# A change to a kernel

A Trainium2 kernel in Tile for eight cores. Each change is traced through the code before it is run; then its result is given, and at the end why.

## The inputs

From the reference program:

~~~python
D_MODEL = 2048
BATCH = 1
SEQ = 256
DEPTH = 1
CHUNK = 64
EPS = 1e-6
A_WIDTH = D_MODEL
A_GROUPS = 8
A_GROUP_W = A_WIDTH // A_GROUPS
A_BLOCK = 128
B_HEAD_DIM = 128
B_HEADS = D_MODEL // B_HEAD_DIM
KV_LATENT = D_MODEL // 4
IDX_HEADS = D_MODEL // 128
IDX_DIM = 64
TOPK_MAX = 256
Q_BLOCK = 128
D_FF = ((8 * D_MODEL + 3 * 256 - 1) // (3 * 256)) * 256
SPLIT_SIZES = (2 * A_WIDTH, B_HEADS * B_HEAD_DIM, KV_LATENT, IDX_HEADS * IDX_DIM, IDX_DIM, IDX_HEADS, 2 * D_MODEL)
N_IN = 2 * A_WIDTH + B_HEADS * B_HEAD_DIM + KV_LATENT + IDX_HEADS * IDX_DIM + IDX_DIM + IDX_HEADS + 2 * D_MODEL
kernel_name = "hybrid_gmlp_dsa_block"
_first_inputs = setup_float32
_narrow_inputs = setup_float32
~~~

The reference program's inputs, by name, type and shape, before any split over the cores:

~~~text
x: bfloat16 [1, 256, 2048]
norm1_g: bfloat16 [1, 2048]
w_in: bfloat16 [1, 2048, 11856]
a_ln_g: bfloat16 [1, 2048]
a_ln_b: bfloat16 [1, 2048]
a_w_s: bfloat16 [1, 8, 128, 128]
a_b_s: bfloat16 [1, 8, 128]
kv_norm_g: bfloat16 [1, 512]
w_uk: bfloat16 [1, 512, 16, 128]
w_uv: bfloat16 [1, 512, 16, 128]
w_oa: bfloat16 [1, 2048, 2048]
w_ob: bfloat16 [1, 2048, 2048]
w_out: bfloat16 [1, 2048, 2048]
norm2_g: bfloat16 [1, 2048]
w_ff_gate: bfloat16 [1, 2048, 5632]
w_ff_up: bfloat16 [1, 2048, 5632]
w_ff_down: bfloat16 [1, 5632, 2048]
final_g: bfloat16 [2048]
~~~

## The kernel

This version passes the check below. Parts that the changes do not touch are left out, as marked.

~~~python
import numpy as np
import concourse.bass as bass
import concourse.tile as tile
from concourse import mybir
BF = mybir.dt.bfloat16
F32 = mybir.dt.float32
ACT = mybir.ActivationFunctionType
ALU = mybir.AluOpType
AX = mybir.AxisListType
PEE = mybir.EngineType.PE
PLE = mybir.EngineType.Pool
SPE = mybir.EngineType.SP
C8 = ("core_a", "core_b", "hbm")
NEG = -1.0e30
GONE = -3.0e38
G = [list(range(8))]
EPS = 1e-6
def input_shard_spec():
    return {
        "a_ln_g": (None, C8),
        "a_ln_b": (None, C8),
        "a_w_s": (None, C8, None, None),
# ... lines 23 to 43 left out
    key = np.arange(256) // 64
# ... lines 45 to 49 left out
def kernel(tc, ins, outs):
# ... lines 51 to 61 left out
    ):
        ea = ap.tile([128, 2, 2048], BF, name="ea")
        eb = ap.tile([128, 2, 8, 256], BF, name="eb")
        ec = ap.tile([128, 2, 8, 256], BF, name="ec")
        ed = ap.tile([128, 2, 8, 256], BF, name="ed")
        qi = cp.tile([128, 8, 32], F32, name="qi")
        kT = cp.tile([128, 8, 32], F32, name="kT")
        cT = cp.tile([128, 8, 128], BF, name="cT")
        vsa = cp.tile([128, 8, 2, 2], F32, name="vsa")
        bias = cp.tile([128, 2, 256], BF, name="bias")
        s_all9 = cp.tile([128, 9, 4], F32, name="s_all")
        hst9 = cp.tile([128, 9, 2], F32, name="hst")
        s_all, hst = s_all9[:, 0:8], hst9[:, 0:8]
        css = cp.tile([128, 8, 1], F32, name="css")
        pk_all = cp.tile([80, 8, 32], F32, name="pk_all")
        c_part = cp.tile([128, 4, 2, 128], BF, name="c_part")
# ... lines 78 to 81 left out
def _body(tc, nc, ins, out, cc, cp, wp, ap, tp, pp, shared, c_part, s_all9, hst9, t_d, adm_d):
    V, S, PE, GP, SY = nc.vector, nc.scalar, nc.tensor, nc.gpsimd, nc.sync
    ea, eb, ec, ed, qi, kT, cT, vsa, bias, hst, s_all, css, pk_all = shared
    c_all = ec[:, 0].rearrange("p r t -> p (r t)")[:, 0:1024].rearrange("p (r t) -> p r t", r=8)
    x = ins["x"]
    wv = ins["w_in"][0].rearrange("(k p) n -> p k n", p=128)
    SYNC = mybir.DependencyInfo(mybir.DependencyClass.Sync, mybir.DependencyReason.DATA)
    sems = list(cc.sems)
    def exch(dst, src, pat, kind="repeat", **kw):
        sem = sems.pop(0)
        kw[kind] = pat
        inc = cc.remote_dma_broadcast_einops(dst, src, remote_sem=sem, **kw)
        cc.wait_inc(sem, inc, acquire=[dst])
    def gather(dst, src):
        exch(dst, src, "R p t -> S p R t")
    paced = []
    pace = [4]
    gate_on = None
    SCALE = 128.0 ** -0.5
    def ld(out, in_):
        d = SY.dma_start(out=out, in_=in_)
        if len(paced) >= pace[0]:
            tc.add_manual_dep(d.ins, paced[-pace[0]].ins.name, SYNC, reason="pace")
        elif gate_on is not None:
            tc.add_manual_dep(d.ins, gate_on.ins.name, SYNC, reason="behind the exchange")
        paced.append(d)
    w_g = wp.tile([128, 16, 704], BF, name="w_g")
    w_up = wp.tile([128, 16, 704], BF, name="w_up")
    xn = w_up[:].rearrange("p k n -> p (k n)")[:, 0:4096].rearrange("p (a d) -> p a d", a=2)
    xr = x[0].rearrange("(a p) d -> p a d", p=128)
    tblb = cp.tile([128, 256], BF, name="tblb")
    identb = tblb[:, 0:128]
    g1n = cp.tile([16, 128], BF, name="g1n")
    w_v = wp.tile([128, 16, 256], BF, name="w_v", tag="wbig", bufs=5)
    def x_chunk(c):
        SY.dma_start(out=xn[:, :, c * 512 : (c + 1) * 512], in_=xr[:, :, c * 512 : (c + 1) * 512])
    x_chunk(0)
    S.dma_start(out=g1n[:], in_=ins["norm1_g"][0].rearrange("(k p) -> k p", p=128))
    SY.dma_start(out=tblb[:], in_=t_d[:, :])
# ... lines 121 to 128 left out
    tiny = cp.tile([128, 1], F32, name="tiny")
    V.memset(tiny[:], 0.0)
    S.activation(out=tiny[:], in_=tiny[:], func=ACT.Gelu_apprx_tanh)
    pid = SY.partition_id()
    vpid = V.partition_id()
    w_kw = wp.tile([128, 2, 80], BF, name="w_kw")
    w_qi = wp.tile([128, 16, 128], BF, name="w_qi", tag="t4", bufs=2)
    w_ck = wp.tile([128, 2, 512], BF, name="w_ck", tag="t4", bufs=2)
    def halves(t, src, n=4):
        w = t.shape[1] // n
        for i in range(n):
            ld(t[:, i * w : (i + 1) * w, :], src[:, i * w : (i + 1) * w])
    def big(name):
        return wp.tile([128, 16, 256], BF, name=name, tag="wbig", bufs=5)
    def wbig(name, off):
        t = big(name)
        halves(t, wv[:, :, bass.ds(pid * 256 + off, 256)])
        return t
    def wsq(name, key):
        t = big(name)
        halves(t, ins[key][0].rearrange("(k p) n -> p k n", p=128))
        return t
    for c in range(4):
        ld(w_v[:, c * 4 : c * 4 + 4, :], wv[:, c * 4 : c * 4 + 4, bass.ds(pid * 256 + 2048, 256)])
        if c == 0:
            x_chunk(3)
    halves(w_qi, wv[:, :, bass.ds(pid * 128 + 6656, 128)])
    ld(w_kw[:], wv[:, bass.ds(pid * 2, 2), slice(7680, 7760)])
    ld(w_ck[:], wv[:, bass.ds(pid * 2, 2), slice(6144, 6656)])
    w_q = big("w_q")
    small = cp.tile([8, 128], BF, name="small")
    wsn = cp.tile([128, 128], BF, name="wsn")
    adm = cp.tile([32, 256], F32, name="adm_s")
    lng = cp.tile([128, 256], BF, name="lng")
    lnb = cp.tile([128, 256], BF, name="lnb")
    bs = cp.tile([128, 128], BF, name="bs")
    for c in range(4):
        ld(w_q[:, c * 4 : c * 4 + 4, :], wv[:, c * 4 : c * 4 + 4, bass.ds(pid * 256 + 4096, 256)])
        if c == 0:
            SY.dma_start(out=small[0:4, :], in_=ins["kv_norm_g"][0].rearrange("(a p) -> a p", p=128))
        elif c == 1:
            SY.dma_start(out=small[4:6, :], in_=ins["norm2_g"][0].rearrange("(a p) -> a p", p=128))
        elif c == 2:
            SY.dma_start(out=wsn[:], in_=ins["a_w_s"][0, 0])
        else:
            SY.dma_start(out=adm[:], in_=adm_d[bass.ds(pid, 1), :, :].rearrange("a p k -> (a p) k"))
    identf_t = cp.tile([128, 224], F32, name="identf")
    identf = identf_t[:, 0:128]
    esel = identf_t[:, 128:160]
    hmask = identf_t[:, 160:224].rearrange("p (r h) -> p r h", r=4)
    onesf = cp.tile([128, 128], F32, name="onesf")
    V.memset(onesf[:], 1.0)
    onesw = cp.tile([128, 128], BF, name="onesw")
    V.memset(onesw[:], 1.0)
    onesb = onesw[:, 0:1]
    mhalf = cp.tile([128, 4], F32, name="mhalf")
    V.memset(mhalf[:], -0.5)
    GP.tensor_copy(out=identf_t[:], in_=tblb[:, 0:224])
    def acc(shape, name):
        return pp.tile(shape, F32, name=name, tag="acc", bufs=4)
    def ptr(shape, name, dt=BF):
        return pp.tile(shape, dt, name=name, tag="tr", bufs=2)
    def psm(shape, name, dt=F32):
        return pp.tile(shape, dt, name=name, tag="sm", bufs=2)
    def t1k(shape, name, dt=F32):
        return tp.tile(shape, dt, name=name, tag="t1k", bufs=6)
    def rsqrt_mean(dst, src):
        GP.tensor_tensor(out=dst, in0=src, in1=mhalf[:, 0 : src.shape[-1]], op=ALU.pow)
    def rsqrt(dst, src, scale):
        n = src.shape[-1]
        t = tp.tile([src.shape[0], n], F32, name="rs_t")
        V.tensor_scalar(out=t[:], in0=src, scalar1=scale, scalar2=EPS, op0=ALU.mult, op1=ALU.add)
        GP.tensor_tensor(out=dst, in0=t[:], in1=mhalf[0 : src.shape[0], 0:n], op=ALU.pow)
    def bcast_d(nat, on_act=False):
        d = t1k([128, 2, 128], "bc_d")
        for a in range(2):
            if on_act:
                S.activation(out=d[:, a, :], in_=identf, func=ACT.Copy, scale=nat[:, a : a + 1])
            else:
                V.tensor_scalar(out=d[:, a, :], in0=identf, scalar1=nat[:, a : a + 1], scalar2=None, op0=ALU.mult)
        return d
    def bcast_hl(nat):
        hi = tp.tile([128, 2], BF, name="bc_h")
        V.tensor_copy(out=hi[:], in_=nat[:])
        hl = tp.tile([128, 2, 2], F32, name="bc_hl")
        V.tensor_copy(out=hl[:, 0], in_=hi[:])
        V.tensor_tensor(out=hl[:, 1], in0=nat[:], in1=hi[:], op=ALU.subtract)
        d = t1k([128, 2, 2, 128], "bc_e", BF)
        for i in range(2):
            for a in range(2):
                V.tensor_scalar(out=d[:, i, a, :], in0=identb, scalar1=hl[:, i, a : a + 1], scalar2=None, op0=ALU.mult)
        return d
    def bcast_hl_mm(d, name, on_act=False):
        ps = psm([128, 2, 128], "bc_ps")
        for i in range(2):
            PE.matmul(ps[:].rearrange("p a t -> p (a t)"), onesw[:], d[:, i].rearrange("p a t -> p (a t)"), start=(i == 0), stop=(i == 1))
        r = cp.tile([128, 2, 128], F32, name=name)
        (S.copy if on_act else V.tensor_copy)(out=r[:], in_=ps[:])
        return r
    def bcast_mm(d, name, on_act=False):
        ps = psm([128, 2, 128], "bc_ps")
        PE.matmul(ps[:].rearrange("p a t -> p (a t)"), onesf[:], d[:].rearrange("p a t -> p (a t)"), start=True, stop=True)
        r = cp.tile([128, 2, 128], F32, name=name)
        (S.copy if on_act else V.tensor_copy)(out=r[:], in_=ps[:])
        return r
    pwarm = acc([128, 512], "pwarm")
    def warm(n):
        for _ in range(n):
            PE.matmul(pwarm[:], zeros[:, 0:128], zeros, start=True, stop=True)
    warm(5)
    PE.matmul(pwarm[:, 0:256], zeros[:, 0:128], zeros[:, 0:256], start=True, stop=True)
    pg1 = ptr([128, 16], "pg1")
    PE.transpose(pg1[:], g1n[:], identb[0:16, 0:16])
    g1f = cp.tile([128, 16], F32, name="g1f")
    V.tensor_copy(out=g1f[:], in_=pg1[:])
    xh = ap.tile([128, 16, 256], BF, name="xh")
    xl = eb[:].rearrange("p a r t -> p (a r) t")
    junk = tp.tile([128, 256], BF, name="junk", bufs=1)
    pq = acc([128, 256], "pq")
    pqv = pq[:].rearrange("p (s a t) -> p s a t", s=8, a=2)
    def qi_mm(src, k, start, stop):
        PE.matmul(pqv, w_qi[:, k, :], src[:, k, :].rearrange("p (a s t) -> p s a t", a=2, s=8), start=start, stop=stop)
    vg = cp.tile([128, 2, 256], F32, name="vg", tag="C2", bufs=1)
    vst = cp.tile([128, 2, 2], F32, name="vst")
    ss = cp.tile([128, 2], F32, name="ss")
    rsx = cp.tile([128, 2], F32, name="rsx")
    pts = []
    pvs = [acc([128, 256], "pv") for _ in range(2)]
    def lo(k):
        V.scalar_tensor_tensor(out=xl[:, k, :], in0=pts[k // 4][:, k % 4, :], scalar=g1f[:, k : k + 1], in1=xh[:, k, :], op0=ALU.mult, op1=ALU.subtract)
    def v_mm(c):
        for tt in range(2):
            for k in range(c * 4, c * 4 + 4):
                PE.matmul(pvs[tt][:], xh[:, k, tt * 128 : (tt + 1) * 128], w_v[:, k, :], start=(k == 0), stop=(k == 15))
# ... lines 263 to 281 left out
    for tt in range(2):
        S.activation(out=ed[:, 0].rearrange("p r t -> p (r t)"), in_=xn[:, tt, :], func=ACT.Square, accum_out=ss[:, tt : tt + 1])
    rs_t = tp.tile([128, 2], F32, name="rs_t")
    V.tensor_scalar(out=rs_t[:], in0=ss[:], scalar1=1.0 / 2048, scalar2=EPS, op0=ALU.mult, op1=ALU.add)
    rsqrt_mean(rsx[:], rs_t[:])
    xc = tp.tile([128, 2, 2, 256], BF, name="xc", tag="gu")
    V.tensor_copy(out=xc[:, 0], in_=xh[:, bass.ds(vpid * 2, 2), :])
    V.tensor_copy(out=xc[:, 1], in_=xl[:, bass.ds(vpid * 2, 2), :])
# ... lines 290 to 310 left out
    for tt in range(2):
        S.activation(out=vg[:, tt, :], in_=pvs[tt][:], func=ACT.Gelu_apprx_tanh, scale=rsx[:, tt : tt + 1], accum_out=vst[:, 0, tt : tt + 1])
    for tt in range(2):
        S.activation(out=ed[:, 0, 0, :], in_=vg[:, tt, :], func=ACT.Square, accum_out=vst[:, 1, tt : tt + 1])
    kT_own = cp.tile([128, 32], F32, name="kT_own")
    V.tensor_reduce(out=kT_own[0:64, :], in_=pk_all[0:64].rearrange("p r t -> p t r"), axis=AX.X, op=ALU.add)
    k_copy = V.tensor_copy(out=kT_own[64:128, :], in_=kT_own[0:64, :])
    qi_own = t1k([128, 8, 32], "qi_own")
    V.tensor_copy(out=qi_own[:].rearrange("p s t -> p (s t)"), in_=pq[:])
# ... lines 320 to 323 left out
    wix = cp.tile([16, 4, 32], F32, name="wix")
    V.tensor_reduce(out=wix[:, 0, :], in_=pk_all[64:80].rearrange("p r t -> p t r"), axis=AX.X, op=ALU.add)
    V.tensor_copy(out=wix[:, 1:4, :], in_=wix[:, 0:1, :].to_broadcast([16, 3, 32]))
    xo = cp.tile([128, 2, 256], BF, name="xo")
    V.tensor_copy(out=xo[:], in_=xn[:, :, bass.ds(vpid * 256, 256)])
    qT = cp.tile([128, 2, 256], BF, name="qT")
    pqq = acc([128, 2, 256], "pqq")
    def q_mm(n, ks):
        for k in ks:
            PE.matmul(pqq[:, n, :], w_q[:, k, n * 128 : (n + 1) * 128], xh[:, k, :], start=(k == 0), stop=(k == 15))
    q_mm(0, range(16))
    rxf = rxb[:].rearrange("p a t -> p (a t)")
    nsr = cp.tile([128, 2], F32, name="nsr")
    V.tensor_scalar(out=nsr[:], in0=rsx[:], scalar1=-SCALE, scalar2=None, op0=ALU.mult)
    psr = cp.tile([128, 2], F32, name="psr")
    V.tensor_scalar(out=psr[:], in0=rsx[:], scalar1=SCALE, scalar2=None, op0=ALU.mult)
    rxc = cp.tile([128, 128], F32, name="rxc")
    V.tensor_copy(out=rxc[:], in_=rxf[:, bass.ds((vpid % 2) * 128, 128)])
    gt = [cp.tile([128, 2, 256], BF, name=f"g{nm}") for nm in "ab"]
    pgt = [None, None]
    def gate_mm(i, n, ks=range(16)):
        if n == 0 and ks[0] == 0:
            pgt[i] = acc([128, 2, 256], "pg")
        w = (w_ga, w_gb)[i]
        for k in ks:
            PE.matmul(pgt[i][:, n, :], w[:, k, n * 128 : (n + 1) * 128], xh[:, k, :], start=(k == 0), stop=(k == 15))
    def gate_act(i):
        gs = tp.tile([128, 2, 256], F32, name="gu")
        V.tensor_tensor(out=gs[:], in0=pgt[i][:], in1=rxf.unsqueeze(1).to_broadcast([128, 2, 256]), op=ALU.mult)
        th = tp.tile([128, 2, 256], BF, name="th", bufs=1)
        S.activation(out=th[:], in_=gs[:], func=ACT.Tanh, scale=0.5)
        V.tensor_scalar(out=gt[i][:], in0=th[:], scalar1=0.5, scalar2=0.5, op0=ALU.mult, op1=ALU.add)
    psm_w = psm([128, 16], "psm_w")
    PE.matmul(psm_w[:], wix[:].rearrange("p r t -> p (r t)"), identf[0:16, 0:16], start=True, stop=True)
    kTs = cp.tile([128, 2, 8, 16], F32, name="kTs")
    V.tensor_tensor(
# ... lines 360 to 364 left out
    wm = cp.tile([128, 4, 16], F32, name="wm")
    V.tensor_tensor(out=wm[:], in0=hmask, in1=psm_w[:].unsqueeze(1).to_broadcast([128, 4, 16]), op=ALU.mult)
    wrt = cp.tile([128, 4], F32, name="wrt")
    V.tensor_reduce(out=wrt[:], in_=wm[:], axis=AX.X, op=ALU.add)
    pws = ptr([128, 128], "pws")
    PE.transpose(pws[:], wsn[:], identb)
    psml = ptr([128, 8], "psml")
    PE.transpose(psml[:, 0:6], small[0:6, :], identb[0:6, 0:6])
    wsT = cp.tile([128, 128], BF, name="wsT")
    S.copy(out=wsT[:], in_=pws[:])
    GP.memset(wsT[64:128, 0:64], 0.0)
    kvg = cp.tile([128, 6], F32, name="kvg")
    S.copy(out=kvg[:], in_=psml[:, 0:6])
    rl = None
    for hh2 in range(2):
        for half in range(2):
            pl = (acc if rl is None or hh2 == 0 else psm)([128, 256], "pl")
            pr = slice(hh2 * 64, (hh2 + 1) * 64)
            PE.matmul(pl[:], qi[pr, half * 4 : (half + 1) * 4, :].rearrange("p r t -> p (r t)"), kTs[pr].rearrange("p a r t -> p (a r t)"), start=True, stop=True)
            rt = half * 2 + hh2
            if rt == 3:
                pcr = ptr([128, 128], "pcr", F32)
                for r in range(8):
                    PE.matmul(pcr[:], identb, c_all[:, r, :], start=(r == 0), stop=(r == 7))
                c_own = cp.tile([128, 128], BF, name="c_own")
                c_done = V.tensor_tensor(out=c_own[:], in0=pcr[:], in1=rxc[:], op=ALU.mult)
                gather(cT[:], c_own[:])
            rn = tp.tile([128, 256], F32, name="rl", bufs=2)
            if rl is None:
                V.tensor_scalar(out=rn[:], in0=pl[:], scalar1=0.0, scalar2=wrt[:, rt : rt + 1], op0=ALU.max, op1=ALU.mult)
            else:
                re_ = t1k([128, 256], "re_")
                S.activation(out=re_[:], in_=pl[:], func=ACT.Relu)
                V.scalar_tensor_tensor(out=rn[:], in0=re_[:], scalar=wrt[:, rt : rt + 1], in1=rl[:], op0=ALU.mult, op1=ALU.add)
            rl = rn
    w_u = big("w_u")
    uw = wv[:, :, bass.ds(pid * 256, 256)]
    gate_on = pk_copy
    paced.clear()
    halves(w_u[:, 0:8, :], uw[:, 0:8], 2)
    gate_on = k_copy
    paced.clear()
    halves(w_u[:, 8:16, :], uw[:, 8:16], 2)
    w_uk = wp.tile([128, 4, 2, 128], BF, name="w_uk")
    ld(w_uk[:], ins["w_uk"][0].rearrange("(k p) h d -> p k h d", p=128))
    w_uv = wp.tile([128, 4, 256], BF, name="w_uv")
    SY.dma_start(out=lng[:], in_=ins["a_ln_g"][0:1, :].to_broadcast([128, 256]))
    ld(w_uv[:], ins["w_uv"][0].rearrange("(k p) h d -> p k (h d)", p=128))
    SY.dma_start(out=lnb[:], in_=ins["a_ln_b"][0:1, :].to_broadcast([128, 256]))
    w_ga = big("w_ga")
    gav = wv[:, :, bass.ds(pid * 256 + 7760, 256)]
    SY.dma_start(out=bs[:], in_=ins["a_b_s"][0, 0:1, :].to_broadcast([128, 128]))
    gate_on = c_done
    paced.clear()
    halves(w_ga, gav)
    w_gb = wbig("w_gb", 9808)
    w_oa = wsq("w_oa_s", "w_oa")
    w_ob = big("w_ob_s")
    obv = ins["w_ob"][0].rearrange("(k p) n -> p k n", p=128)
    halves(w_ob[:, 0:4], obv[:, 0:4], 1)
    q_mm(1, range(16))
    def topk(n, between=None):
        nonlocal sc, tk
        for i in range(n):
            m8 = tp.tile([32, 8], F32, name="m8")
            tk = V.max(out=m8[:], in_=sc[:])
            if i == 0 and between is not None:
                between()
            sn = tp.tile([32, 256], F32, name="sn")
            V.match_replace(out=sn[:], in_to_replace=m8[:], in_values=sc[:], imm_value=GONE)
            sc = sn
    tk = None
    sc = cp.tile([32, 256], F32, name="sc")
    pu = acc([128, 2, 256], "pu")
    for n in range(2):
        for k in range(16):
            PE.matmul(pu[:, n, :], w_u[:, k, n * 128 : (n + 1) * 128], xh[:, k, :], start=(k == 0), stop=(k == 15))
            if n == 0 and k == 0:
                psc = psm([32, 256], "psc")
                PE.matmul(psc[:], esel, rl[:], start=True, stop=True)
                c_sq = cp.tile([128, 128], BF, name="c_sq")
                S.activation(out=c_sq[:], in_=c_own[:], func=ACT.Square)
                pcs = psm([128, 1], "pcs")
                PE.matmul(pcs[:], c_sq[:], onesb, start=True, stop=True)
                css_own = cp.tile([128, 1], F32, name="css_own")
                S.copy(out=css_own[:], in_=pcs[:])
                gather(css[:], css_own[:])
                S.copy(out=qT[:], in_=pqq[:])
                V.tensor_tensor(out=sc[:], in0=psc[:], in1=adm[:], op=ALU.add)
                vs4 = cp.tile([128, 4], F32, name="vs4")
                topk(1, lambda: V.tensor_reduce(out=vs4[:], in_=vsa[:].rearrange("p r a s -> p (a s) r"), axis=AX.X, op=ALU.add))
    mv = cp.tile([128, 4], F32, name="mv")
    GP.tensor_scalar(out=mv[:], in0=vs4[:], scalar1=1.0 / 2048, scalar2=None, op0=ALU.mult)
    msq = cp.tile([128, 2], F32, name="msq")
    GP.tensor_tensor(out=msq[:], in0=mv[:, 0:2], in1=mv[:, 0:2], op=ALU.mult)
    var = cp.tile([128, 2], F32, name="var")
    GP.tensor_tensor(out=var[:], in0=mv[:, 2:4], in1=msq[:], op=ALU.subtract)
    vare = cp.tile([128, 2], F32, name="vare")
    GP.tensor_scalar(out=vare[:], in0=var[:], scalar1=0.0, scalar2=EPS, op0=ALU.max, op1=ALU.add)
    rsv = cp.tile([128, 2], F32, name="rsv")
    GP.tensor_tensor(out=rsv[:], in0=vare[:], in1=mhalf[:, 0:2], op=ALU.pow)
    mr = cp.tile([128, 2], F32, name="mr")
    GP.tensor_tensor(out=mr[:], in0=mv[:, 0:2], in1=rsv[:], op=ALU.mult)
    nmv = cp.tile([128, 2], F32, name="nmv")
    GP.tensor_scalar(out=nmv[:], in0=mr[:], scalar1=-1.0, scalar2=None, op0=ALU.mult)
    cTf = cT[:].rearrange("p (k a) t -> p k (a t)", a=2)
    cg = ec[:, 1, 4:8, :]
    for k in range(4):
        S.activation(out=cg[:, k, :], in_=cTf[:, k, :], func=ACT.Copy, scale=kvg[:, k : k + 1])
    vn = cp.tile([128, 2, 256], BF, name="vn")
    us = tp.tile([128, 2, 256], F32, name="gu")
    v1s = []
    for tt in range(2):
        v1 = t1k([128, 256], "v1", BF)
        S.activation(out=v1[:], in_=vg[:, tt, :], func=ACT.Identity, scale=rsv[:, tt : tt + 1], bias=nmv[:, tt : tt + 1])
        v1s.append(v1)
    uc = tp.tile([128, 2, 256], F32, name="gu")
    S.copy(out=uc[:], in_=pu[:])
    gate_mm(0, 0, range(8))
    pkh = acc([128, 2, 256], "pkh")
# ... lines 485 to 492 left out
    csum = cp.tile([128, 2], F32, name="csum")
    topk(1, lambda: V.tensor_reduce(out=csum[:], in_=css[:].rearrange("p (k a) s -> p a (k s)", a=2), axis=AX.X, op=ALU.add))
    rsc = cp.tile([128, 2], F32, name="rsc")
    cse = cp.tile([128, 2], F32, name="cse")
    GP.tensor_scalar(out=cse[:], in0=csum[:], scalar1=1.0 / 512, scalar2=EPS, op0=ALU.mult, op1=ALU.add)
    rsqrt_mean(rsc[:], cse[:])
    for tt in range(2):
        v2 = t1k([128, 256], "v2", BF)
        GP.tensor_tensor(out=v2[:], in0=v1s[tt][:], in1=lng[:], op=ALU.mult)
        GP.tensor_tensor(out=vn[:, tt, :], in0=v2[:], in1=lnb[:], op=ALU.add)
    GP.tensor_tensor(out=us[:], in0=uc[:], in1=rxf.unsqueeze(1).to_broadcast([128, 2, 256]), op=ALU.mult)
    rcd = bcast_d(rsc, on_act=True)
    rcb = bcast_mm(rcd, "rcb", on_act=True)
    vh = cp.tile([128, 2, 256], BF, name="vh")
    uT = cp.tile([128, 2, 256], F32, name="uT", tag="D2", bufs=1)
    topk(2)
    for a in range(2):
        S.activation(out=vh[:, a, :], in_=pvh[:, a, :], func=ACT.Copy, scale=rsc[:, a : a + 1])
    S.activation(out=uT[:], in_=us[:], func=ACT.Gelu_apprx_tanh)
    S.activation(out=tiny[:], in_=tiny[:], func=ACT.Exp)
    gate_mm(0, 0, range(8, 16))
    topk(1)
    w_gu = wp.tile([128, 16, 128], BF, name="w_gu", tag="t4", bufs=2)
    b0 = cp.tile([32, 256], F32, name="b0")
    gate_on = V.tensor_scalar(out=b0[:], in0=sc[:], scalar1=-2.0e38, scalar2=NEG, op0=ALU.is_gt, op1=ALU.mult)
    paced.clear()
    halves(w_ob[:, 4:16], obv[:, 4:16], 3)
    w_out = big("w_out_s")
    outv = ins["w_out"][0].rearrange("(k p) n -> p k n", p=128)
    halves(w_out[:, 0:4], outv[:, 0:4], 1)
    gv = ins["w_ff_gate"][0].rearrange("(k p) n -> p k n", p=128)
    uv_ = ins["w_ff_up"][0].rearrange("(k p) n -> p k n", p=128)
    b_own = cp.tile([32, 256], BF, name="b_own")
    V.tensor_tensor(out=b_own[:], in0=b0[:], in1=adm[:], op=ALU.add)
    exch(bias[:], b_own[:], "R (a t) s -> S (R t) a s", sizes={"a": 2})
    khT = cp.tile([128, 2, 256], BF, name="khT")
    V.tensor_tensor(out=khT[:], in0=pkh[:], in1=rcb[:].rearrange("p a t -> p (a t)").unsqueeze(1).to_broadcast([128, 2, 256]), op=ALU.mult)
    ya_own = cp.tile([128, 512], BF, name="ya_own")
    gate_mm(0, 1, range(8))
    psv = ptr([128, 2, 2, 128], "psv", F32)
    for n in range(2):
        for tt in range(2):
            PE.matmul(psv[:, n, tt, :], vn[:, tt, n * 128 : (n + 1) * 128], wsT[:], start=True, stop=True)
    sv = cp.tile([128, 4, 128], F32, name="sv", tag="B2", bufs=1)
    V.tensor_tensor(out=sv[:], in0=psv[:].rearrange("p n a t -> p (n a) t"), in1=bs[:].unsqueeze(1).to_broadcast([128, 4, 128]), op=ALU.add)
    gate_mm(0, 1, range(8, 12))
    pats, sms, pes, pbs = [], [], [], []
    sbs = wp.tile([128, 2, 2, 256], F32, name="sbs", tag="t4", bufs=2)
    for tt in range(2):
        nk = 128 * (tt + 1)
        pat = acc([128, 2, 256], "pat")
        for h in range(2):
            PE.matmul(pat[:, h, 0:nk], qT[:, h, tt * 128 : (tt + 1) * 128], khT[:, h, 0:nk], start=True, stop=True)
        pats.append(pat)
    for tt in range(2):
        nk = 128 * (tt + 1)
        pat = pats[tt]
        mx = tp.tile([128, 2], F32, name="mx")
        sb = sbs[:, tt]
        for h in range(2):
            V.tensor_tensor_reduce(out=sb[:, h, 0:nk], in0=pat[:, h, 0:nk], in1=bias[:, tt, 0:nk], scale=1.0, scalar=GONE, op0=ALU.add, op1=ALU.max, accum_out=mx[:, h : h + 1])
        nm = tp.tile([128, 2], F32, name="nm")
        for h in range(2):
            V.tensor_scalar(out=nm[:, h : h + 1], in0=mx[:, h : h + 1], scalar1=nsr[:, tt : tt + 1], scalar2=None, op0=ALU.mult)
        sm = tp.tile([128, 2], F32, name="sm_")
        pe_ = t1k([128, 2, 256], "pe_", BF)
        for h in range(2):
            S.activation(out=pe_[:, h, 0:nk], in_=sb[:, h, 0:nk], func=ACT.Exp, bias=nm[:, h : h + 1], scale=psr[:, tt : tt + 1], accum_out=sm[:, h : h + 1])
        sms.append(sm)
        pes.append(pe_)
    GP.tensor_tensor(out=ya_own[:], in0=sv[:].rearrange("p a t -> p (a t)"), in1=uT[:].rearrange("p a t -> p (a t)"), op=ALU.mult)
    ya = ea[:].rearrange("p a d -> p (a d)").rearrange("p (r t) -> p r t", r=8)
    gather(ya, ya_own[:])
    for tt in range(2):
        nk = 128 * (tt + 1)
        ri = tp.tile([128, 2], F32, name="ri")
        V.reciprocal(out=ri[:], in_=sms[tt][:])
        for h in range(2):
            pb = tp.tile([128, 256], BF, name="pb", bufs=4)
            V.tensor_scalar(out=pb[:, 0:nk], in0=pes[tt][:, h, 0:nk], scalar1=ri[:, h : h + 1], scalar2=None, op0=ALU.mult)
            pbs.append(pb)
    def p_transpose(tt):
        pT = ptr([128, 2, 2, 128], "pT")
        for h in range(2):
            for a in range(tt + 1):
                PE.transpose(pT[:, h, a, :], pbs[tt * 2 + h][:, a * 128 : (a + 1) * 128], identb)
        pTs = tp.tile([128, 2, 2, 128], BF, name="pTs")
        near = V.tensor_copy(out=pTs[:, :, 0 : tt + 1, :], in_=pT[:, :, 0 : tt + 1, :])
        return pTs, near
    def attend(tt, pTs):
        py = psm([128, 2, 128], "py")
        for h in range(2):
            for a in range(tt + 1):
                PE.matmul(py[:, h, :], vh[:, a, h * 128 : (h + 1) * 128], pTs[:, h, a, :], start=(a == 0), stop=(a == tt))
        yb_own = tp.tile([128, 2, 128], BF, name="yb_own")
        S.copy(out=yb_own[:], in_=py[:])
        gather(eb[:, tt], yb_own[:].rearrange("p n t -> p (n t)"))
    gate_mm(0, 1, range(12, 16))
    gate_mm(1, 0, range(14))
    pxo = psm([128, 2, 256], "pxo", BF)
    for n in range(2):
        for tt in range(2):
            PE.transpose(pxo[:, n, tt * 128 : (tt + 1) * 128], xo[:, tt, n * 128 : (n + 1) * 128], identb)
    xoT = cp.tile([128, 2, 256], BF, name="xoT")
    S.copy(out=xoT[:], in_=pxo[:])
    pT0, _ = p_transpose(0)
    gate_mm(1, 0, range(14, 16))
    gate_mm(1, 1, range(4))
    pT1, gate_on = p_transpose(1)
    paced.clear()
    halves(w_out[:, 4:16], outv[:, 4:16], 3)
    halves(w_g[:, 0:8, 0:256], gv[:, 0:8, 0:256], 2)
    def u01(i):
        ld(w_up[:, i * 4 : i * 4 + 4, 0:256], uv_[:, i * 4 : i * 4 + 4, 0:256])
    attend(0, pT0)
    gate_mm(1, 1, range(4, 8))
# ... lines 609 to 616 left out
    av = cp.tile([128, 2, 256], F32, name="av", tag="C2", bufs=1)
    xg = cp.tile([128, 2, 256], F32, name="xg", tag="B2", bufs=1)
    for o in range(2):
        V.tensor_scalar(out=xg[:, o, :], in0=xoT[:, o, :], scalar1=kvg[:, 4 + o : 5 + o], scalar2=None, op0=ALU.mult)
    hT = cp.tile([128, 2, 256], F32, name="hT", tag="D2", bufs=1)
    hnat = cp.tile([128, 2, 256], F32, name="hnat")
    hst_own = cp.tile([128, 2], F32, name="hst_own")
    def square_mm(name, w, rhs):
        p = acc([128, 2, 128], name)
        for o in range(2):
            for k in range(16):
                PE.matmul(p[:, o, :], w[:, k, o * 128 : (o + 1) * 128], rhs(k // 2, k % 2), start=(k == 0), stop=(k == 15))
        return p
    def split_mm(name, w, rhs, interleave):
        ps = [acc([128, 128], f"{name}{o}") for o in range(2)]
        order = [(n, o) for n in range(2) for o in range(2)] if interleave else [(n, o) for o in range(2) for n in range(2)]
        for n, o in order:
            for r in range(8):
                PE.matmul(ps[o][:], w[:, 2 * r + n, o * 128 : (o + 1) * 128], rhs(r, n), start=(n == 0 and r == 0), stop=(n == 1 and r == 7))
        return ps
    def mix(tt):
        ts = slice(tt * 128, (tt + 1) * 128)
        pa = square_mm("pa", w_oa, lambda r, n: yav[:, r, n, tt, :])
        V.tensor_tensor(out=av[:, :, ts], in0=pa[:], in1=gt[0][:, :, ts], op=ALU.mult)
        bm = t1k([128, 2, 128], "bm")
        m_own = tp.tile([128, 2, 128], BF, name="m_own")
        if tt == 0:
            pb_ = square_mm("pb_", w_ob, lambda r, n: yv[:, tt, r, n, :])
            near = V.tensor_tensor(out=bm[:], in0=pb_[:], in1=gt[1][:, :, ts], op=ALU.mult)
            V.tensor_tensor(out=m_own[:], in0=bm[:], in1=av[:, :, ts], op=ALU.add)
            gather(ec[:, tt], m_own[:].rearrange("p n t -> p (n t)"))
            return near
        pbs_ = split_mm("pb_", w_ob, lambda r, n: yv[:, tt, r, n, :], False)
        for o in range(2):
            near = V.tensor_tensor(out=bm[:, o], in0=pbs_[o][:], in1=gt[1][:, o, ts], op=ALU.mult)
            V.tensor_tensor(out=m_own[:, o], in0=bm[:, o], in1=av[:, o, ts], op=ALU.add)
            gather(mv_[:, tt, :, o, :], m_own[:, o])
        return near
    def project(tt):
        ts = slice(tt * 128, (tt + 1) * 128)
        hg_own = tp.tile([128, 2, 128], BF, name="hg_own")
        ph = split_mm("ph", w_out, lambda r, n: mv_[:, tt, r, n, :], tt == 1)
        for o in range(2):
            near = V.scalar_tensor_tensor(out=hg_own[:, o, :], in0=ph[o][:], scalar=kvg[:, 4 + o : 5 + o], in1=xg[:, o, ts], op0=ALU.mult, op1=ALU.add)
            gather(hv[:, tt, :, o, :], hg_own[:, o, :])
        for o in range(2):
            V.tensor_tensor(out=hT[:, o, ts], in0=ph[o][:], in1=xoT[:, o, ts], op=ALU.add)
        return near
    def h_rows(tt):
        phn = psm([128, 256], "phn")
        for n in range(2):
            tr = PE.transpose(phn[:, n * 128 : (n + 1) * 128], hT[:, n, tt * 128 : (tt + 1) * 128], identf)
        S.activation(out=junk[:], in_=phn[:], func=ACT.Square, scale=2048**-0.5, accum_out=hst_own[:, tt : tt + 1])
        V.tensor_copy(out=hnat[:, tt, :], in_=phn[:])
        return tr
    gate_on = mix(0)
    paced.clear()
    halves(w_g[:, 8:16, 0:256], gv[:, 8:16, 0:256], 2)
    gate_on = mix(1)
    paced.clear()
    u01(0)
# ... lines 678 to 682 left out
    fg = cp.tile([128, 256], BF, name="fg")
# ... lines 684 to 686 left out
    fbuf = [ea[:, 0], ea[:, 1], eb[:, 0], eb[:, 1], ec[:, 0], ec[:, 1]]
    fbuf = [f.rearrange("p (r t) -> p r t", r=8) if i < 2 else f for i, f in enumerate(fbuf)]
    sgs = {}
    def ffn_mm(ps, w, cs, tts=None):
        for tt in (None,) if tts is None else tts:
            for i in range(16):
                n, r = (i % 2, i // 2) if tts is None else (i // 8, i % 8)
                rhs = hv[:, :, r, n, :] if tt is None else hv[:, tt, r, n, :]
                dst = ps.rearrange("p (a t) -> p a t", a=2)
                PE.matmul(dst if tt is None else dst[:, tt, :], w[:, 2 * r + n, cs], rhs, start=(i == 0), stop=(i == 15))
    def gate_silu(j, ps):
        gs = t1k([128, 256], "gs")
        V.tensor_tensor(out=gs[:], in0=ps, in1=rhf, op=ALU.mult)
        sg = tp.tile([128, 256], F32, name="sg", bufs=4)
        S.activation(out=sg[:], in_=gs[:], func=ACT.Silu)
        V.tensor_tensor(out=sg[:], in0=sg[:], in1=rhf, op=ALU.mult)
        sgs[j] = sg
    fo = [None]
    def up_mul(j, ps):
        f_own = tp.tile([128, 256], BF, name="f_own", tag="f_own", bufs=4)
        fo[0] = V.tensor_tensor(out=f_own[:], in0=ps, in1=sgs[j][:], op=ALU.mult)
        gather(fbuf[j], f_own[:])
    def cols(j):
        return slice(j * 128, (j + 1) * 128)
    first = [(acc([128, 256], f"p{nm}{j}"), w, j) for nm, w in (("g", w_g), ("u", w_up)) for j in range(2)]
    for p, w, j in first[0:2]:
        ffn_mm(p[:], w, cols(j), (0,))
    gate_on = h_rows(1)
    S.activation(out=tiny[:], in_=tiny[:], func=ACT.Silu)
    gather(hst[:], hst_own[:])
    paced.clear()
    wdn = ins["w_ff_down"][0].rearrange("(r f) n -> r f n", r=8)
    w_dp = [wp.tile([128, 2, 8, 256], BF, name=f"w_dp{j}", tag="wbig", bufs=5) for j in range(3)]
    w_d = [w_dp[j // 2][:, j % 2] for j in range(5)]
    w_dr = w_dp[2][:, 1, 0:4]
    for i in range(8):
        w, v, k = (w_g, gv, i) if i < 4 else (w_up, uv_, i - 4)
        ld(w[:, k * 4 : k * 4 + 4, 256:704], v[:, k * 4 : k * 4 + 4, 256:704])
        SY.dma_start(out=w_dp[2][i * 16 : (i + 1) * 16, 1, 0:4, :], in_=wdn[i, 640:704, :].rearrange("(c p) n -> p c n", p=16))
    SY.dma_start(out=fg[:], in_=ins["final_g"][:].unsqueeze(0).to_broadcast([128, 256]))
    pace[0] = 6
    for j in range(4):
        halves(w_d[j], wdn[:, j * 128 : (j + 1) * 128, :].rearrange("r p n -> p r n"), 2)
    pace[0] = 4
    hss = cp.tile([128, 2], F32, name="hss")
    V.tensor_reduce(out=hss[:], in_=hst9[:].rearrange("p r a -> p a r"), axis=AX.X, op=ALU.add)
    rsh = cp.tile([128, 2], F32, name="rsh")
    rsqrt_mean(rsh[:], hss[:])
    rhd = bcast_hl(rsh)
    for p, w, j in first[0:2]:
        ffn_mm(p[:], w, cols(j), (1,))
    ffn_mm(first[2][0][:], w_up, cols(0), (0, 1))
    ffn_mm(first[3][0][:], w_up, cols(1), (0,))
    rhf = bcast_hl_mm(rhd, "rhb")[:].rearrange("p a t -> p (a t)")
    for p, w, j in first[0:2]:
        gate_silu(j, p[:])
# ... lines 743 to 745 left out
    for j in range(2, 5):
        p = acc([128, 256], "pg")
        ffn_mm(p[:], w_g, cols(j))
        gate_silu(j, p[:])
    for i, w in enumerate((w_g, w_up)):
        V.tensor_copy(out=w_gu[:, :, i * 64 : (i + 1) * 64], in_=w[:, :, 640:704])
    for j in range(2, 5):
# ... lines 753 to 755 left out
        if j == 3:
            gate_on = fo[0]
            paced.clear()
            halves(w_d[4], wdn[:, 512:640, :].rearrange("r p n -> p r n"), 2)
    p = acc([128, 256], "pgu")
    ffn_mm(p[:], w_gu, slice(0, 128))
    f_own = tp.tile([128, 256], BF, name="f_own", tag="f_own", bufs=4)
    gu = tp.tile([128, 2, 256], F32, name="gu")
    sg = tp.tile([128, 256], F32, name="sg", bufs=4)
    V.tensor_tensor(out=gu[0:64, 0, :], in0=p[0:64, :], in1=rhf[0:64, :], op=ALU.mult)
    S.activation(out=sg[0:64, :], in_=gu[0:64, 0, :], func=ACT.Silu)
    V.tensor_tensor(out=gu[0:64, 1, :], in0=p[64:128, :], in1=rhf[64:128, :], op=ALU.mult)
    V.tensor_tensor(out=f_own[0:64, :], in0=sg[0:64, :], in1=gu[0:64, 1, :], op=ALU.mult)
# ... lines 769 to 772 left out
    def down(dst, tt, cs, js):
        for j in js:
            for r in range(8 if j < 5 else 4):
                PE.matmul(dst, fbuf[j][:, r, tt * 128 : (tt + 1) * 128], w_d[j][:, r, cs] if j < 5 else w_dr[:, r, cs], start=(j == 0 and r == 0), stop=(j == 5 and r == 3))
    halves_ = [slice(0, 128), slice(128, 256)]
    quarters = [(pd0[0], 0, 0), (pd0[1], 0, 1), (pd1[0], 1, 0), (pd1[1], 1, 1)]
    for p_, tt, h in quarters:
        down(p_[:], tt, halves_[h], range(2))
    for p_, tt, h in quarters[0:3]:
# ... lines 782 to 786 left out
    s_own = cp.tile([128, 4], F32, name="s_own")
    def tail(i, ps, tt, cs):
        n = cs.stop - cs.start
        h2 = t1k([128, 256], "h2")[:, 0:n]
        V.tensor_tensor(out=h2, in0=ps, in1=hnat[:, tt, cs], op=ALU.add)
        o_own = tp.tile([128, 256], BF, name="o_own", tag="f_own", bufs=4)
        V.tensor_tensor_reduce(out=junk[:, 0:n], in0=h2, in1=h2, scale=1.0 / 2048, scalar=0.0, op0=ALU.mult, op1=ALU.add, accum_out=s_own[:, i : i + 1])
        V.tensor_tensor(out=o_own[:, 0:n], in0=h2, in1=fg[:, cs], op=ALU.mult)
        if i % 2:
            gather(s_all[:, :, i - 1 : i + 1], s_own[:, i - 1 : i + 1])
        gather(ed[:, tt, :, cs], o_own[:, 0:n])
    def scale(i, n):
        so = tp.tile([128, 1], F32, name="so")
        V.tensor_reduce(out=so[:], in_=s_all9[:, :, i : i + n], axis=AX.XY, op=ALU.add)
        rf = tp.tile([128, 1], F32, name="rf")
        rsqrt_mean(rf[:], so[:])
        return rf
    def store(tt, rf):
        res = xh[:].rearrange("p (a k) t -> p a (k t)", a=2)[:, tt, :]
        for a, b, on_act in ((0, 512, True), (512, 2048, False)) if tt == 0 else ((0, 512, False), (512, 1472, False), (1472, 2048, True)):
            o_ = ed[:, tt].rearrange("p r t -> p (r t)")[:, a:b]
            if on_act:
                S.activation(out=res[:, a:b], in_=o_, func=ACT.Copy, scale=rf[:])
            else:
                V.tensor_scalar(out=res[:, a:b], in0=o_, scalar1=rf[:], scalar2=None, op0=ALU.mult)
            (S if on_act else SY).dma_start(out=out[0, tt * 128 : (tt + 1) * 128, a:b], in_=res[:, a:b])
# ... lines 813 to 821 left out
~~~

## The check

Each version is built for the chip and then run in the instruction-level simulator with its race detector on. The run must end, and the outputs must be finite and agree with the reference within bounds. A version can fail by a data race, a semaphore race, a deadlock, NaN or inf, wrong values, a read of memory that it has not written, or a refusal by the build. The simulator fills memory that was never written with NaN and refuses most reads of bytes that still belong to an earlier tile. Tile gives a tile its slot at its first write; tiles of one tag take their slots in the order in which the code first writes them, while other ready work may be reordered; a deadlock over slots is found when the kernel is built.

## Change 1, to the kernel above

~~~diff
--- before.py
+++ after.py
@@ -156,11 +156,9 @@
     ld(w_kw[:], wv[:, bass.ds(pid * 2, 2), slice(7680, 7760)])
     ld(w_ck[:], wv[:, bass.ds(pid * 2, 2), slice(6144, 6656)])
     w_q = big("w_q")
-    small = cp.tile([8, 128], BF, name="small")
+    small = cp.tile([10, 128], BF, name="small")
     wsn = cp.tile([128, 128], BF, name="wsn")
     adm = cp.tile([32, 256], F32, name="adm_s")
-    lng = cp.tile([128, 256], BF, name="lng")
-    lnb = cp.tile([128, 256], BF, name="lnb")
     bs = cp.tile([128, 128], BF, name="bs")
     for c in range(4):
         ld(w_q[:, c * 4 : c * 4 + 4, :], wv[:, c * 4 : c * 4 + 4, bass.ds(pid * 256 + 4096, 256)])
@@ -168,6 +166,8 @@
             SY.dma_start(out=small[0:4, :], in_=ins["kv_norm_g"][0].rearrange("(a p) -> a p", p=128))
         elif c == 1:
             SY.dma_start(out=small[4:6, :], in_=ins["norm2_g"][0].rearrange("(a p) -> a p", p=128))
+            for i, key in ((6, "a_ln_g"), (8, "a_ln_b")):
+                SY.dma_start(out=small[i : i + 2, :], in_=ins[key][0].rearrange("(a p) -> a p", p=128))
         elif c == 2:
             SY.dma_start(out=wsn[:], in_=ins["a_w_s"][0, 0])
         else:
@@ -199,35 +199,25 @@
         t = tp.tile([src.shape[0], n], F32, name="rs_t")
         V.tensor_scalar(out=t[:], in0=src, scalar1=scale, scalar2=EPS, op0=ALU.mult, op1=ALU.add)
         GP.tensor_tensor(out=dst, in0=t[:], in1=mhalf[0 : src.shape[0], 0:n], op=ALU.pow)
-    def bcast_d(nat, on_act=False):
-        d = t1k([128, 2, 128], "bc_d")
-        for a in range(2):
-            if on_act:
-                S.activation(out=d[:, a, :], in_=identf, func=ACT.Copy, scale=nat[:, a : a + 1])
-            else:
-                V.tensor_scalar(out=d[:, a, :], in0=identf, scalar1=nat[:, a : a + 1], scalar2=None, op0=ALU.mult)
-        return d
-    def bcast_hl(nat):
+    def bcast_hl(nat, on_act=False):
         hi = tp.tile([128, 2], BF, name="bc_h")
-        V.tensor_copy(out=hi[:], in_=nat[:])
+        E = GP if on_act else V
+        E.tensor_copy(out=hi[:], in_=nat[:])
         hl = tp.tile([128, 2, 2], F32, name="bc_hl")
-        V.tensor_copy(out=hl[:, 0], in_=hi[:])
-        V.tensor_tensor(out=hl[:, 1], in0=nat[:], in1=hi[:], op=ALU.subtract)
+        E.tensor_copy(out=hl[:, 0], in_=hi[:])
+        E.tensor_tensor(out=hl[:, 1], in0=nat[:], in1=hi[:], op=ALU.subtract)
         d = t1k([128, 2, 2, 128], "bc_e", BF)
         for i in range(2):
             for a in range(2):
-                V.tensor_scalar(out=d[:, i, a, :], in0=identb, scalar1=hl[:, i, a : a + 1], scalar2=None, op0=ALU.mult)
+                if on_act:
+                    S.activation(out=d[:, i, a, :], in_=identb, func=ACT.Copy, scale=hl[:, i, a : a + 1])
+                else:
+                    V.tensor_scalar(out=d[:, i, a, :], in0=identb, scalar1=hl[:, i, a : a + 1], scalar2=None, op0=ALU.mult)
         return d
     def bcast_hl_mm(d, name, on_act=False):
         ps = psm([128, 2, 128], "bc_ps")
         for i in range(2):
             PE.matmul(ps[:].rearrange("p a t -> p (a t)"), onesw[:], d[:, i].rearrange("p a t -> p (a t)"), start=(i == 0), stop=(i == 1))
-        r = cp.tile([128, 2, 128], F32, name=name)
-        (S.copy if on_act else V.tensor_copy)(out=r[:], in_=ps[:])
-        return r
-    def bcast_mm(d, name, on_act=False):
-        ps = psm([128, 2, 128], "bc_ps")
-        PE.matmul(ps[:].rearrange("p a t -> p (a t)"), onesf[:], d[:].rearrange("p a t -> p (a t)"), start=True, stop=True)
         r = cp.tile([128, 2, 128], F32, name=name)
         (S.copy if on_act else V.tensor_copy)(out=r[:], in_=ps[:])
         return r
@@ -368,13 +358,13 @@
     V.tensor_reduce(out=wrt[:], in_=wm[:], axis=AX.X, op=ALU.add)
     pws = ptr([128, 128], "pws")
     PE.transpose(pws[:], wsn[:], identb)
-    psml = ptr([128, 8], "psml")
-    PE.transpose(psml[:, 0:6], small[0:6, :], identb[0:6, 0:6])
+    psml = ptr([128, 10], "psml")
+    PE.transpose(psml[:], small[:], identb[0:10, 0:10])
     wsT = cp.tile([128, 128], BF, name="wsT")
     S.copy(out=wsT[:], in_=pws[:])
     GP.memset(wsT[64:128, 0:64], 0.0)
-    kvg = cp.tile([128, 6], F32, name="kvg")
-    S.copy(out=kvg[:], in_=psml[:, 0:6])
+    kvg = cp.tile([128, 10], F32, name="kvg")
+    S.copy(out=kvg[:], in_=psml[:])
     rl = None
     for hh2 in range(2):
         for half in range(2):
@@ -397,31 +387,39 @@
                 S.activation(out=re_[:], in_=pl[:], func=ACT.Relu)
                 V.scalar_tensor_tensor(out=rn[:], in0=re_[:], scalar=wrt[:, rt : rt + 1], in1=rl[:], op0=ALU.mult, op1=ALU.add)
             rl = rn
+    pwb = ptr([128, 128], "pwb", F32)
+    PE.matmul(pwb[:], onesw[:], wsT[:], start=True, stop=True)
+    lnr = cp.tile([128, 2, 128], F32, name="lnr")
+    for n in range(2):
+        S.activation(out=lnr[:, n, :], in_=pwb[:], func=ACT.Copy, scale=kvg[:, 8 + n : 9 + n])
+    GP.tensor_tensor(out=lnr[:], in0=lnr[:], in1=bs[:].unsqueeze(1).to_broadcast([128, 2, 128]), op=ALU.add)
     w_u = big("w_u")
     uw = wv[:, :, bass.ds(pid * 256, 256)]
     gate_on = pk_copy
     paced.clear()
-    halves(w_u[:, 0:8, :], uw[:, 0:8], 2)
+    halves(w_u[:, 0:8, :], uw[:, 0:8], 1)
     gate_on = k_copy
     paced.clear()
-    halves(w_u[:, 8:16, :], uw[:, 8:16], 2)
+    halves(w_u[:, 8:16, :], uw[:, 8:16], 1)
     w_uk = wp.tile([128, 4, 2, 128], BF, name="w_uk")
     ld(w_uk[:], ins["w_uk"][0].rearrange("(k p) h d -> p k h d", p=128))
     w_uv = wp.tile([128, 4, 256], BF, name="w_uv")
-    SY.dma_start(out=lng[:], in_=ins["a_ln_g"][0:1, :].to_broadcast([128, 256]))
     ld(w_uv[:], ins["w_uv"][0].rearrange("(k p) h d -> p k (h d)", p=128))
-    SY.dma_start(out=lnb[:], in_=ins["a_ln_b"][0:1, :].to_broadcast([128, 256]))
     w_ga = big("w_ga")
     gav = wv[:, :, bass.ds(pid * 256 + 7760, 256)]
     SY.dma_start(out=bs[:], in_=ins["a_b_s"][0, 0:1, :].to_broadcast([128, 128]))
     gate_on = c_done
     paced.clear()
-    halves(w_ga, gav)
-    w_gb = wbig("w_gb", 9808)
-    w_oa = wsq("w_oa_s", "w_oa")
+    pace[0] = 3
+    halves(w_ga, gav, 2)
+    w_gb = big("w_gb")
+    halves(w_gb, wv[:, :, bass.ds(pid * 256 + 9808, 256)], 2)
+    w_oa = big("w_oa_s")
+    halves(w_oa, ins["w_oa"][0].rearrange("(k p) n -> p k n", p=128), 2)
     w_ob = big("w_ob_s")
     obv = ins["w_ob"][0].rearrange("(k p) n -> p k n", p=128)
     halves(w_ob[:, 0:4], obv[:, 0:4], 1)
+    pace[0] = 4
     q_mm(1, range(16))
     def topk(n, between=None):
         nonlocal sc, tk
@@ -473,11 +471,8 @@
         S.activation(out=cg[:, k, :], in_=cTf[:, k, :], func=ACT.Copy, scale=kvg[:, k : k + 1])
     vn = cp.tile([128, 2, 256], BF, name="vn")
     us = tp.tile([128, 2, 256], F32, name="gu")
-    v1s = []
     for tt in range(2):
-        v1 = t1k([128, 256], "v1", BF)
-        S.activation(out=v1[:], in_=vg[:, tt, :], func=ACT.Identity, scale=rsv[:, tt : tt + 1], bias=nmv[:, tt : tt + 1])
-        v1s.append(v1)
+        S.activation(out=vn[:, tt, :], in_=vg[:, tt, :], func=ACT.Identity, scale=rsv[:, tt : tt + 1], bias=nmv[:, tt : tt + 1])
     uc = tp.tile([128, 2, 256], F32, name="gu")
     S.copy(out=uc[:], in_=pu[:])
     gate_mm(0, 0, range(8))
@@ -496,13 +491,9 @@
     cse = cp.tile([128, 2], F32, name="cse")
     GP.tensor_scalar(out=cse[:], in0=csum[:], scalar1=1.0 / 512, scalar2=EPS, op0=ALU.mult, op1=ALU.add)
     rsqrt_mean(rsc[:], cse[:])
-    for tt in range(2):
-        v2 = t1k([128, 256], "v2", BF)
-        GP.tensor_tensor(out=v2[:], in0=v1s[tt][:], in1=lng[:], op=ALU.mult)
-        GP.tensor_tensor(out=vn[:, tt, :], in0=v2[:], in1=lnb[:], op=ALU.add)
     GP.tensor_tensor(out=us[:], in0=uc[:], in1=rxf.unsqueeze(1).to_broadcast([128, 2, 256]), op=ALU.mult)
-    rcd = bcast_d(rsc, on_act=True)
-    rcb = bcast_mm(rcd, "rcb", on_act=True)
+    rcd = bcast_hl(rsc, on_act=True)
+    rcb = bcast_hl_mm(rcd, "rcb", on_act=True)
     vh = cp.tile([128, 2, 256], BF, name="vh")
     uT = cp.tile([128, 2, 256], F32, name="uT", tag="D2", bufs=1)
     topk(2)
@@ -516,7 +507,7 @@
     b0 = cp.tile([32, 256], F32, name="b0")
     gate_on = V.tensor_scalar(out=b0[:], in0=sc[:], scalar1=-2.0e38, scalar2=NEG, op0=ALU.is_gt, op1=ALU.mult)
     paced.clear()
-    halves(w_ob[:, 4:16], obv[:, 4:16], 3)
+    halves(w_ob[:, 4:16], obv[:, 4:16], 1)
     w_out = big("w_out_s")
     outv = ins["w_out"][0].rearrange("(k p) n -> p k n", p=128)
     halves(w_out[:, 0:4], outv[:, 0:4], 1)
@@ -534,7 +525,8 @@
         for tt in range(2):
             PE.matmul(psv[:, n, tt, :], vn[:, tt, n * 128 : (n + 1) * 128], wsT[:], start=True, stop=True)
     sv = cp.tile([128, 4, 128], F32, name="sv", tag="B2", bufs=1)
-    V.tensor_tensor(out=sv[:], in0=psv[:].rearrange("p n a t -> p (n a) t"), in1=bs[:].unsqueeze(1).to_broadcast([128, 4, 128]), op=ALU.add)
+    for n in range(2):
+        V.scalar_tensor_tensor(out=sv[:, 2 * n : 2 * n + 2, :], in0=psv[:, n], scalar=kvg[:, 6 + n : 7 + n], in1=lnr[:, n, :].unsqueeze(1).to_broadcast([128, 2, 128]), op0=ALU.mult, op1=ALU.add)
     gate_mm(0, 1, range(8, 12))
     pats, sms, pes, pbs = [], [], [], []
     sbs = wp.tile([128, 2, 2, 256], F32, name="sbs", tag="t4", bufs=2)
@@ -600,8 +592,9 @@
     gate_mm(1, 1, range(4))
     pT1, gate_on = p_transpose(1)
     paced.clear()
-    halves(w_out[:, 4:16], outv[:, 4:16], 3)
-    halves(w_g[:, 0:8, 0:256], gv[:, 0:8, 0:256], 2)
+    halves(w_out[:, 4:8], outv[:, 4:8], 1)
+    halves(w_out[:, 8:16], outv[:, 8:16], 1)
+    halves(w_g[:, 0:8, 0:256], gv[:, 0:8, 0:256], 1)
     def u01(i):
         ld(w_up[:, i * 4 : i * 4 + 4, 0:256], uv_[:, i * 4 : i * 4 + 4, 0:256])
     attend(0, pT0)
@@ -671,7 +664,7 @@
         return tr
     gate_on = mix(0)
     paced.clear()
-    halves(w_g[:, 8:16, 0:256], gv[:, 8:16, 0:256], 2)
+    halves(w_g[:, 8:16, 0:256], gv[:, 8:16, 0:256], 1)
     gate_on = mix(1)
     paced.clear()
     u01(0)
@@ -721,12 +714,12 @@
     w_dr = w_dp[2][:, 1, 0:4]
     for i in range(8):
         w, v, k = (w_g, gv, i) if i < 4 else (w_up, uv_, i - 4)
-        ld(w[:, k * 4 : k * 4 + 4, 256:704], v[:, k * 4 : k * 4 + 4, 256:704])
+        if k % 2 == 0:
+            ld(w[:, k * 4 : k * 4 + 8, 256:704], v[:, k * 4 : k * 4 + 8, 256:704])
         SY.dma_start(out=w_dp[2][i * 16 : (i + 1) * 16, 1, 0:4, :], in_=wdn[i, 640:704, :].rearrange("(c p) n -> p c n", p=16))
     SY.dma_start(out=fg[:], in_=ins["final_g"][:].unsqueeze(0).to_broadcast([128, 256]))
-    pace[0] = 6
     for j in range(4):
-        halves(w_d[j], wdn[:, j * 128 : (j + 1) * 128, :].rearrange("r p n -> p r n"), 2)
+        halves(w_d[j], wdn[:, j * 128 : (j + 1) * 128, :].rearrange("r p n -> p r n"), 1)
     pace[0] = 4
     hss = cp.tile([128, 2], F32, name="hss")
     V.tensor_reduce(out=hss[:], in_=hst9[:].rearrange("p r a -> p a r"), axis=AX.X, op=ALU.add)
@@ -756,7 +749,7 @@
         if j == 3:
             gate_on = fo[0]
             paced.clear()
-            halves(w_d[4], wdn[:, 512:640, :].rearrange("r p n -> p r n"), 2)
+            halves(w_d[4], wdn[:, 512:640, :].rearrange("r p n -> p r n"), 1)
     p = acc([128, 256], "pgu")
     ffn_mm(p[:], w_gu, slice(0, 128))
     f_own = tp.tile([128, 256], BF, name="f_own", tag="f_own", bufs=4)
~~~

### Trace

1. The diff, hunk by hunk.
 - `small` grows from 8 to 10 partitions; tiles `lng` and `lnb` go.
 - Two DMAs load `a_ln_g` and `a_ln_b` into `small[6:8]` and `small[8:10]`.
 - `bcast_d` and `bcast_mm` go; `bcast_hl` gains `on_act`, with GP and S instructions.
 - `psml` becomes [128, 10] (PSUM tag "tr"), `kvg` becomes [128, 10].
 - New: `pwb` (PSUM tag "tr"), a matmul with `onesw` and `wsT`, and `lnr` [128, 2, 128] F32, scaled by S and then added to `bs` by GP.
 - `w_u`, `w_ga`, `w_gb`, `w_oa`, `w_ob`, `w_out`, `w_g`, `w_up` and `w_d` are loaded by fewer, larger DMAs; `pace[0]` is 3 for a while; the value 6 goes.
 - The `lng` and `lnb` loads go; the `bs` load stays where it was.
 - `vn` is written by S directly; `v1`, `v2` and the two GP products go.
 - `rcb` comes from `bcast_hl` and `bcast_hl_mm`.
 - `sv` is formed by two `scalar_tensor_tensor` instructions.

2. Loads into `small`. The loop is `for i, key in ((6, "a_ln_g"), (8, "a_ln_b"))`, so rows 6:8 and 8:10 are written. With `kv_norm_g` in 0:4 and `norm2_g` in 4:6, all ten rows have a writer before the transpose. `ins[key][0]` must hold 256 elements per core. The removed load `ins["a_ln_g"][0:1, :].to_broadcast([128, 256])` shows a second dimension of 256, so `(a p) -> a p` with p=128 gives [2, 128], matching the destination. `input_shard_spec` is partly left out, but these old lines settle the shape.

3. Transpose and `kvg`. `PE.transpose(psml[:], small[:], identb[0:10, 0:10])` takes 10 partitions of 128 columns and gives [128, 10] in bf16. The Trainium skill (PSUM) says that 2-byte transposes write slots in pairs, as whole words, so an odd count or a stepped output would go wrong. Here the count is 10, even, unit step, starting at the tile's start: each element lands in place. `S.copy(out=kvg[:], in_=psml[:])` then fills all ten columns. Old readers use 0..3 and 4+o; new ones use `6 + n` and `8 + n`, at most 9. In range.

4. `pwb`. Does the "tr" ring, bufs=2, close on itself? Printed first writes run `pws`, `psml`, `pcr`, `pwb`, later `psv`. `pwb` needs the slot of `psml`, whose last reader is the `kvg` copy, or of `pws`, whose last reader is the `wsT` copy; neither waits on `pwb`. `psv` needs an earlier slot, and the readers of `pcr` (`c_own`) and `pwb` (two S instructions) come before it. No cycle there.
 The matmul reads `onesw`, bf16 [128, 128], set by `V.memset(onesw[:], 1.0)`, and `wsT`, bf16, written by `S.copy` with its lower-left block cleared by `GP.memset(wsT[64:128, 0:64], 0.0)`. The output is [128, 128] F32, 512 bytes per partition, under one bank. Every partition then holds the column sums of `wsT`.

5. The algebra. Formerly `vn` was normalised v times g plus b, and `psv` was its product with `wsT`, plus `bs`. Now `vn` is only normalised, so out[d, t] should be g[d] · psv + b[d] · colsum[t] + bs[t]. The partition of `psv[:, n, tt, :]` is feature n*128+p, and `kvg[:, 6 + n : 7 + n]` holds g at n*128+p. The term `pwb * kvg[:, 8 + n]` is b · colsum. The formula matches, provided that `lnr` truly contains `bs`.

6. That proviso concerns the new line `GP.tensor_tensor(out=lnr[:], in0=lnr[:], in1=bs[:].unsqueeze(1).to_broadcast([128, 2, 128]), op=ALU.add)`. All operands are SBUF, so GP's lack of PSUM access is no issue. Who writes `bs`, and when?
 `bs = cp.tile([128, 128], BF, name="bs")` only declares it. The loop with `w_q` writes `small`, `wsn` and `adm`, never `bs`. The one printed write is `SY.dma_start(out=bs[:], in_=ins["a_b_s"][0, 0:1, :].to_broadcast([128, 128]))`.
 That line stands after `w_u`, `w_uk`, `w_uv` and `w_ga = big("w_ga")`. The new GP line stands right after the `rl` loop, before `w_u = big("w_u")`. The code runs straight through, with no enclosing loop, so the read is traced first and the write second.

7. Could dependency tracking swap the two? Dependencies come from the tile's access history in traced order. With the read first, the pair is a write-after-read: the DMA waits for GP, never GP for the DMA. Reordering of ready work cannot reverse this, since it would break that very dependency.
 Could an omitted line load `bs` earlier? Omitted blocks lie between its declaration and the new read (263-281, 290-310, 320-323, 360-364). Nothing printed points to one, and the retained load would be a second load of the same bias. In the old code the first printed reader of `bs` was the `sv` line, far below the load, which is why that place was safe. The addition of `bs` has moved ahead of its only printed writer.
 So GP reads a tile that nothing has written, and that has no slot from a first write yet.

8. Consequence. Were the read allowed, `lnr` would hold NaN or another tile's bytes, and `sv`, `ya_own` and the outputs would follow. The read itself comes before any of those values, and it is a read of memory that was never written.

9. `bcast_hl` with `on_act=True`. `hi` is bf16 from GP, `hl[:, 0]` its F32 copy, `hl[:, 1]` the remainder; all SBUF, legal on GP. S scales `identb` by a [128, 1] column into bf16 `d`. `bcast_hl_mm` sums both parts with start on i=0, stop on i=1. Hi plus lo keeps about 16 significant bits of `rsc`. Sound. No printed call to `bcast_d` or `bcast_mm` remains; omitted lines cannot be checked.

10. `vn` from S: `vg`, `rsv` and `nmv` have writers above, and both halves are written before `psv`. The `t1k` ring loses v1 and v2 with all their readers, so no wait is left behind.

11. `sv`: in0 `psv[:, n]` is [128, 2, 128] in PSUM, in1 is `lnr` in SBUF broadcast over 2, the output `sv[:, 2 * n : 2 * n + 2, :]` is the same shape. Only one tensor input is in PSUM, which the Trainium skill (PSUM) requires of VectorE. n=0 fills rows 0:2, n=1 rows 2:4.

12. Bulk loads. `halves(w_u[:, 0:8, :], ..., 1)` still covers 8 rows; `w_ga` in 2 covers 0:8 and 8:16; `w_ob[:, 4:16]` in 1 covers 12; `w_out` is 4:8 and 8:16. In the last loop `k % 2 == 0` gives k=0 and 2 for each of `w_g` and `w_up`, so rows 0:8 and 8:16. With `pace[0]` at 3, `paced[-3]` exists, since the test is `len(paced) >= 3`; these edges point to earlier loads. Coverage is complete.

13. Weighing. The loads, the transpose, the algebra and the PSUM ring hold. The read of `bs` ahead of its only printed write is fixed by program order, so it occurs on every schedule. A builder objection to a read from a tile without a slot, or NaN noticed later, are lesser alternatives. The forecast is a failure by a read of unwritten memory at the `lnr` addition.

Verdict before the run: it reads memory that it has not written, or goes out of bounds (chance of passing: 4 in 100).

### Result

The version read memory that it had not written, or went out of bounds.

~~~text
concourse.bass_interp.WorkerFailure: Worker process crashed during simulation: 1 (exit code 1), 2 (exit code 1), 3 (exit code 1), 4 (exit code 1), 5 (exit code 1), 6 (exit code 1), 7 (exit code 1), 8 (exit code 1)
Worker 1 raised RuntimeError: Attempt to read data for sbuf tensor bs_168 (id: 33) accessed memory that's uninitialized
(The other workers' errors are in this exception's `raised`, and on stderr.)
~~~

## Trying a fix

Steps 6 and 7 found it: `bs_168` in Worker 1's message is the tile `bs`, which the new `lnr` addition reads above its printed load. The load moves beside the `wsn` load, because `lnr` is wanted early and nothing there needs a slot of another tile.

~~~diff
--- before.py
+++ after.py
@@ -171,4 +171,5 @@
         elif c == 2:
             SY.dma_start(out=wsn[:], in_=ins["a_w_s"][0, 0])
+            SY.dma_start(out=bs[:], in_=ins["a_b_s"][0, 0:1, :].to_broadcast([128, 128]))
         else:
             SY.dma_start(out=adm[:], in_=adm_d[bass.ds(pid, 1), :, :].rearrange("a p k -> (a p) k"))
@@ -408,5 +409,4 @@
     w_ga = big("w_ga")
     gav = wv[:, :, bass.ds(pid * 256 + 7760, 256)]
-    SY.dma_start(out=bs[:], in_=ins["a_b_s"][0, 0:1, :].to_broadcast([128, 128]))
     gate_on = c_done
     paced.clear()
~~~

The only load of `bs` now comes before the addition in program order, so `GP.tensor_tensor` waits for it. The 256 bytes per partition were already claimed, and the load waits on no later work. The failed run passed the build, so the new names and shapes hold. A second fault behind the first, in the values or the paced loads, remains possible but looks unlikely from the recounted algebra and coverage. Chance of passing: 88 in 100.

The patched version passed the check.

The run bears out the cause: with the load of `bs` ahead of the GP addition, the read finds written bytes and no second fault shows. The patch cures the fault, adds no wait beyond that dependency and keeps the change whole; it gives up only the late place of that load. Moving the `lnr` addition below the old load would also do by the code. Neither hunk was tested alone, and the patched version was not run on a chip.

## Why change 1 failed

Dependencies follow the order in which the code issues accesses: a load below a read waits for that read and cannot feed it. The rule is how Tile orders the accesses of a tile, and the run's message agrees with it. Before the change the only printed reader was the `sv` addition, far below the load.

By the code a chip would be harmed too: `lnr` would take whatever those bytes held, and `sv` and the output would follow. Not run.

The trace in hindsight. The forecast was right, and steps 6 and 7 decided it. The message also settles the doubt in step 7 about an earlier load in omitted lines: none had written the bytes read.

The counts in steps 2, 3, 4 and 12 hold: ten rows of `small` are filled by 4 + 2 + 2 + 2, `kvg` indices end at 9, `pwb` takes 512 bytes per partition, and the last loop's two loads of 8 cover 0:16 of each weight.

Step 9 left open whether omitted lines call `bcast_d` or `bcast_mm`; the patched version passed with both removed. It also keeps the changes cleared in steps 2 to 5 and 10 to 12.

To carry over. When a change brings a constant tile into an earlier computation, find the line that loads that tile and check that the code issues it before the new read. A declaration higher up writes nothing.
